# A change to a kernel

A Trainium2 kernel in Tile for eight cores. Each change is traced through the code before it is run; then its result is given, and at the end why.

## The inputs

From the reference program:

~~~python
D_MODEL = 2048
BATCH = 1
SEQ = 256
DEPTH = 1
MIX_WIDTH = D_MODEL
ATTN_HEAD_DIM = 128
ATTN_WIDTH = MIX_WIDTH // 2
ATTN_HEADS = ATTN_WIDTH // ATTN_HEAD_DIM
MOBA_BLOCK = 256
MOBA_TOPK = 3
MOBA_QCHUNK = 32
REL_BUCKETS = 32
REL_MAX_DIST = 128
SSM_WIDTH = MIX_WIDTH - ATTN_WIDTH
SSM_HEAD_DIM = 64
SSM_HEADS = SSM_WIDTH // SSM_HEAD_DIM
SSM_GROUPS = 2
SSM_HEADS_PER_GROUP = SSM_HEADS // SSM_GROUPS
SSM_STATE = 128
SSM_CONV = 4
SSM_CHUNK = 128
SSM_CONV_CH = SSM_WIDTH + 2 * SSM_GROUPS * SSM_STATE
IN_COLS = 3 * ATTN_WIDTH + SSM_WIDTH + SSM_CONV_CH + SSM_HEADS
FFN_HIDDEN = 256 * (-(-8 * D_MODEL // (3 * 256)))
FFN_CONV = 3
NORM_EPS = 1e-6
NEG = -1e30
kernel_name = 'hybrid_moba_ssd_convffn'
_drawn_inputs = setup_float32
def setup_float32(seed: int = 0) -> dict:
    key = jax.random.key(0)
    ks = jax.random.split(key, 18)
    f32 = jnp.float32
    def normal(k, shape, scale):
        return jax.random.normal(k, shape, f32) * scale
    def gain(k, width):
        return 1.0 + normal(k, (DEPTH, width), 0.02)
    x = normal(ks[0], (BATCH, SEQ, D_MODEL), 1.0)
    rel_bias = normal(ks[1], (REL_BUCKETS, ATTN_HEADS), 0.5)
    ln_mix_pre = gain(ks[2], D_MODEL)
    w_in = normal(ks[3], (DEPTH, D_MODEL, IN_COLS), D_MODEL ** -0.5)
    ssm_conv_w = normal(ks[4], (DEPTH, SSM_CONV, SSM_CONV_CH), SSM_CONV ** -0.5)
    ssm_conv_b = normal(ks[5], (DEPTH, SSM_CONV_CH), 0.02)
    dt0 = jnp.exp(jax.random.uniform(ks[6], (DEPTH, SSM_HEADS), f32, math.log(1e-3), math.log(1e-1)))
    dt_bias = dt0 + jnp.log(-jnp.expm1(-dt0))
    a_log = jnp.log(jax.random.uniform(ks[7], (DEPTH, SSM_HEADS), f32, 1.0, 16.0))
    d_skip = 1.0 + normal(ks[8], (DEPTH, SSM_HEADS), 0.1)
    ssm_norm_w = gain(ks[9], SSM_WIDTH)
    w_out = normal(ks[10], (DEPTH, MIX_WIDTH, D_MODEL), MIX_WIDTH ** -0.5)
    ln_mix_post = gain(ks[11], D_MODEL)
    ln_ffn_pre = gain(ks[12], D_MODEL)
    w_ffn_up = normal(ks[13], (DEPTH, D_MODEL, 2 * FFN_HIDDEN), D_MODEL ** -0.5)
    ffn_conv_w = normal(ks[14], (DEPTH, FFN_CONV, 2 * FFN_HIDDEN), FFN_CONV ** -0.5)
    ffn_conv_b = normal(ks[15], (DEPTH, 2 * FFN_HIDDEN), 0.02)
    w_ffn_down = normal(ks[16], (DEPTH, FFN_HIDDEN, D_MODEL), FFN_HIDDEN ** -0.5)
    ln_ffn_post = gain(ks[17], D_MODEL)
    return {'x': x, 'rel_bias': rel_bias, 'ln_mix_pre': ln_mix_pre, 'w_in': w_in,
            'ssm_conv_w': ssm_conv_w, 'ssm_conv_b': ssm_conv_b, 'dt_bias': dt_bias, 'a_log': a_log,
            'd_skip': d_skip, 'ssm_norm_w': ssm_norm_w, 'w_out': w_out, 'ln_mix_post': ln_mix_post,
            'ln_ffn_pre': ln_ffn_pre, 'w_ffn_up': w_ffn_up, 'ffn_conv_w': ffn_conv_w,
            'ffn_conv_b': ffn_conv_b, 'w_ffn_down': w_ffn_down, 'ln_ffn_post': ln_ffn_post}
def setup_float32(seed=0):
    import zlib
    import numpy as np
    out = dict(_drawn_inputs(seed))
    spreads = {}
    factors = {'ssm_norm_w': 3.671,
     'ln_mix_post': 3.532,
     'ln_ffn_pre': 3.511,
     'ffn_conv_b': 3.477,
     'ln_ffn_post': 4.892}
    for name, (base, spread) in spreads.items():
        noise = np.random.default_rng([zlib.crc32(name.encode()), seed]).standard_normal(out[name].shape)
        drawn = base * np.exp(spread * noise) if base else spread * noise
        out[name] = jnp.asarray(drawn.astype(out[name].dtype))
    for name, factor in factors.items():
        out[name] = (out[name] * factor).astype(out[name].dtype)
    return out
def setup_inputs():
    return {k: jnp.asarray(v).astype(jnp.bfloat16) for k, v in setup_float32(0).items()}
~~~

## The kernel

This version passes the check below.

~~~python
import math
import numpy as np
import ml_dtypes
import concourse.bass as bass
from concourse import mybir
from concourse.replica_groups import get_hbm_peer
BF = mybir.dt.bfloat16
F32 = mybir.dt.float32
AF = mybir.ActivationFunctionType
ALU = mybir.AluOpType
AX = mybir.AxisListType
A8 = ("core_a", "core_b", "hbm")
EPS = 1e-6
NEG = -1e30
RT = math.sqrt(2048.0)
RG = math.sqrt(512.0)
ALL = [list(range(8))]
def input_shard_spec():
    return {
        "w_out": (None, None, A8),
        "w_ffn_down": (None, None, A8),
        "ln_mix_post": (None, A8),
        "ln_ffn_post": (None, A8),
        "rel_bias": (None, A8),
        "dt_bias": (None, A8),
        "a_log": (None, A8),
        "d_skip": (None, A8),
        "ssm_norm_w": (None, A8),
    }
def _bucket_onehot():
    e = np.zeros((33, 512), np.float32)
    for i in range(511):
        rel = 255 - i
        if rel < 0:
            e[32, i] = 1.0
            continue
        if rel < 16:
            b = rel
        else:
            v = np.float32(math.log(np.float32(rel) / np.float32(16))) / np.float32(math.log(8.0)) * np.float32(16)
            b = min(16 + int(v), 31)
        e[b, i] = 1.0
    e[32, 511] = 1.0
    return e.astype(ml_dtypes.bfloat16)
def _consts():
    r = np.arange(128)
    ident = np.eye(128, dtype=np.float32)
    mask = np.where(r[None, :] < r[:, None], np.float32(NEG), np.float32(0))
    u = (r[:, None] <= r[None, :]).astype(np.float32)
    lst = (r[:, None] > r[None, :]).astype(np.float32)
    ca = np.concatenate([ident, mask], axis=1).astype(ml_dtypes.bfloat16)
    cb = np.concatenate([u, lst], axis=1).astype(ml_dtypes.bfloat16)
    return ca, cb
def kernel(tc, ins, outs):
    nc = tc.nc
    out = outs[0][0]
    x = ins["x"][0]
    w_in = ins["w_in"][0]
    w_out = ins["w_out"][0]
    w_up = ins["w_ffn_up"][0]
    w_dn = ins["w_ffn_down"][0]
    ca_np, cb_np = _consts()
    ca_d = nc.inline_tensor(ca_np, name="ca")
    cb_d = nc.inline_tensor(cb_np, name="cb")
    e_d = nc.inline_tensor(_bucket_onehot(), name="onehot")
    bias_d = nc.dram_tensor("bias_scr", [128, 512], BF)
    sp = nc.sync
    ET = mybir.EngineType
    pid = sp.snap(sp.partition_id())
    pidg = nc.gpsimd.snap(nc.gpsimd.partition_id())
    V, S, T, G = nc.vector, nc.scalar, nc.tensor, nc.gpsimd
    pidV = V.snap(V.partition_id())
    parV = V.snap(pidV % 2)
    parS = S.snap(S.partition_id() % 2)
    parT = T.snap(T.partition_id() % 2)
    SYNC = mybir.DependencyInfo(mybir.DependencyClass.Sync, mybir.DependencyReason.DATA)
    def mm(o, l, r, start, stop):
        return T.matmul(o, l, r, start=start, stop=stop, skip_group_check=True)
    def exchange(dst, src, t, **kw):
        with tc.collective(replica_groups=ALL, shared_outs=[dst], sems=1, stream=f"h{t}") as cc:
            (rs,) = cc.sems
            inc = cc.remote_dma_broadcast_einops(dst, src, remote_sem=rs, **kw)
            cc.wait_inc(rs, inc, acquire=[dst])
    def pair_exchange(rx, tx, name):
        with tc.collective(replica_groups=ALL, shared_outs=[rx[:]], sems=1, stream=name) as cc:
            for arm in tc.SwitchCoreId([ET.Pool], n=128):
                peer = get_hbm_peer(arm.pa)
                cc.remote_dma(
                    rx[:], tx[:], remote_sem=cc.sems[0], pid=peer.peer_pid, routing_id=peer.peer_routing_id, dma_engine_mask=peer.peer_dma_mask
                )
            cc.wait_inc(cc.sems[0], 16, acquire=[rx[:]])
    def together(*gens):
        gens = list(gens)
        while gens:
            for g in list(gens):
                if next(g, 1):
                    gens.remove(g)
    with tc.sbuf_pool(name="W", bufs=1) as W, tc.psum_pool(name="acc", bufs=5) as PA, tc.psum_pool(
        name="ps", bufs=3
    ) as PS, tc.manual_schedule(engines={ET.PE, ET.Activation, ET.DVE, ET.SP, ET.Pool}):
        keep = [tc.sbuf_pool(name=f"U{n}", bufs=n) for n in (2, 4, 7)]
        R2, R4, R7 = (p.__enter__() for p in keep)
        early = tc.sbuf_pool(name="E", bufs=1)
        E = early.__enter__()
        xt = E.tile([128, 2, 1024], BF, name="xt")
        wi = W.tile([128, 5, 8, 256], BF, name="wi")
        wbc = E.tile([128, 8, 2, 128], BF, name="wbc")
        wdt = E.tile([128, 8, 4], BF, name="wdt")
        xT = E.tile([128, 8, 256], BF, name="xT")
        junk = E.tile([128, 1024], BF, name="junk")
        wo = W.tile([128, 16, 256], BF, name="wo")
        wu = W.tile([128, 16, 2, 704], BF, name="wu")
        xf = W.tile([128, 2, 2048], BF, name="xf")
        ca = W.tile([128, 256], BF, name="ca_s")
        cb = E.tile([128, 256], BF, name="cb_s")
        cf = W.tile([128, 384], F32, name="cf_s")
        ones = W.tile([128, 256], BF, name="ones")
        eoh = E.tile([33, 512], BF, name="eoh")
        idb, maskn = ca[:, 0:128], ca[:, 128:256]
        idf, uf, lstf = cf[:, 0:128], cf[:, 128:256], cf[:, 256:384]
        mhalf = W.tile([128, 8], F32, name="mhalf")
        def rsqrt(dst, src):
            G.tensor_tensor(dst, src, mhalf[:, 0 : src.shape[1]], ALU.pow)
        xv = x.rearrange("(t p) d -> p t d", p=128)
        wv = w_in[bass.ds((pid % 2) * 1024, 1024), :].rearrange("(kb p) c -> p kb c", p=128)
        lnr = E.tile([8, 128], BF, name="lnr")
        nwr = W.tile([1, 128], BF, name="nwr")
        sp.dma_start(out=ca[:], in_=ca_d[:, :])
        for t in range(2):
            sp.dma_start(out=xt[:, t, :], in_=xv[:, t, bass.ds((pid % 2) * 1024, 1024)])
        sp.dma_start(out=lnr[:], in_=ins["ln_mix_pre"][0].rearrange("(kb p) -> kb p", p=128)[bass.ds((pid % 2) * 8, 8), :])
        def wseg(s):
            return sp.dma_start(out=wi[:, s, :, :], in_=wv[:, :, bass.ds((pid // 2) * 256 + 1024 * s, 256)])
        wseg(4)
        for g in range(2):
            sp.dma_start(out=wbc[:, :, g, :], in_=wv[:, :, bass.ds((pid // 4) * 128 + 5120 + 256 * g, 128)])
        sp.dma_start(out=wdt[:], in_=wv[:, :, bass.ds((pid // 2) * 4 + 5632, 4)])
        sp.dma_start(out=eoh[:], in_=e_d[:, :])
        sp.dma_start(out=cb[:], in_=cb_d[:, :])
        sp.dma_start(out=nwr[:], in_=ins["ssm_norm_w"][:, :])
        wseg(0)
        wseg(1)
        def warm(n):
            w = PA.tile([128, 256], F32, tag="acc")
            for i in range(n):
                mm(w[:], ones[:, 0:128], ones[:], i == 0, i == n - 1)
        def held(dma, *deps):
            for d in deps:
                tc.add_manual_dep(dma.ins, d.ins.name, SYNC, reason="hold the load back")
            return dma
        relb = W.tile([33, 1], BF, name="relb")
        V.memset(relb[:], NEG)
        V.memset(ones[:], 1.0)
        V.memset(mhalf[:], -0.5)
        dtb = W.tile([128, 2], BF, name="dtb")
        alg = W.tile([128, 2], BF, name="alg")
        dsk = W.tile([128, 2], BF, name="dsk")
        cw = E.tile([4, 3, 128], BF, name="cw")
        cbr = E.tile([1, 3, 128], BF, name="cbr")
        G.dma_start(out=alg[:], in_=ins["a_log"][0:1, :].to_broadcast([128, 2]))
        G.dma_start(out=dtb[:], in_=ins["dt_bias"][0:1, :].to_broadcast([128, 2]))
        G.dma_start(out=dsk[:], in_=ins["d_skip"][0:1, :].to_broadcast([128, 2]))
        G.dma_start(out=relb[0:32, :], in_=ins["rel_bias"][:, :])
        cwv = ins["ssm_conv_w"][0][:, 1024:1536].rearrange("k (g c) -> k g c", g=2)
        cbv = ins["ssm_conv_b"][:, 1024:1536].rearrange("k (g c) -> k g c", g=2)
        G.dma_start(out=cw[:, 0, :], in_=ins["ssm_conv_w"][0][:, bass.ds(pidg * 128, 128)])
        G.dma_start(out=cw[:, 1:3, :], in_=cwv[:, :, bass.ds((pidg // 4) * 128, 128)])
        G.dma_start(out=cbr[:, 0, :], in_=ins["ssm_conv_b"][:, bass.ds(pidg * 128, 128)])
        G.dma_start(out=cbr[:, 1:3, :], in_=cbv[:, :, bass.ds((pidg // 4) * 128, 128)])
        warm(18)
        early_r = tc.sbuf_pool(name="RE", bufs=3)
        R = early_r.__enter__()
        tx1 = E.tile([128, 396], F32, name="tx1f")
        tx2 = E.tile([128, 2, 128], BF, name="tx2")
        tx3 = E.tile([128, 2, 128], BF, name="tx3")
        tx4 = E.tile([128, 4, 128], BF, name="tx4")
        rx1 = E.tile([128, 396], F32, name="rx1")
        rx2 = E.tile([128, 2, 128], BF, name="rx2")
        rx3 = E.tile([128, 2, 128], BF, name="rx3")
        rx4 = E.tile([128, 4, 128], BF, name="rx4")
        tx1b = tx1[:, 0:384].bitcast(BF).rearrange("p (g f) -> p g f", g=3)
        rx1b = rx1[:, 0:384].bitcast(BF).rearrange("p (g f) -> p g f", g=3)
        raw = E.tile([128, 3, 260], BF, name="raw")
        scr = W.tile([1, 4], F32, name="scr")
        ssq0 = W.tile([128, 2], F32, name="ssq0")
        lnc = W.tile([128, 8], F32, name="lnc")
        V.memset(tx1[:, 384:396], 0.0)
        V.memset(raw[:, :, 0:3], 0.0)
        V.memset(scr[:], 0.0)
        for t in range(2):
            S.activation(junk[:], xt[:, t, :], AF.Square, accum_out=ssq0[:, t : t + 1])
        for kb in range(8):
            tp = PA.tile([128, 256], BF, tag="acc")
            for t in range(2):
                T.transpose(tp[:, 128 * t : 128 * t + 128], xt[:, t, 128 * kb : 128 * kb + 128], idb)
            if kb == 0:
                lnp = PS.tile([128, 8], BF, tag="ps")
                T.transpose(lnp[:], lnr[:], idb[0:8, 0:8])
                V.tensor_scalar(lnc[:], lnp[:], RT, None, ALU.mult)
            if kb in (3, 6):
                S.activation(xT[:, kb, :], tp[:], AF.Copy, scale=lnc[:, kb : kb + 1])
            else:
                V.tensor_scalar(xT[:, kb, :], tp[:], lnc[:, kb : kb + 1], None, ALU.mult)
        V.tensor_scalar(ssq0[:], ssq0[:], 1024 * EPS, None, ALU.add)
        V.tensor_copy(tx1[:, 384:386], ssq0[:])
        V.tensor_copy(xf[:, :, bass.ds(parV * 1024, 1024)], xt[:])
        aneg = W.tile([128, 2], F32, name="aneg")
        S.activation(aneg[:], alg[:], AF.Exp)
        S.activation(scr[:, 0:1], scr[:, 1:2], AF.Softplus)
        def proj(s):
            ps = PA.tile([128, 2, 256], F32, tag="acc")
            for h in range(2):
                for kb in range(8):
                    mm(ps[:, h, :], wi[:, s, kb, 128 * h : 128 * h + 128], xT[:, kb, :], h + kb == 0, kb == 7)
            return ps
        V.tensor_copy(cf[:, 128:384], cb[:])
        V.tensor_copy(cf[:, 0:128], idb)
        xs_ps = proj(4)
        S.activation(tx1b[:, 0:1, :], xs_ps[:, bass.ds(1 - parS, 1), :], AF.Copy)
        bc_ps = PA.tile([128, 2, 256], F32, tag="acc")
        for g in range(2):
            for kb in range(8):
                mm(bc_ps[:, g, :], wbc[:, kb, g, :], xT[:, kb, :], g + kb == 0, kb == 7)
        S.activation(tx1b[:, 1:3, :], bc_ps[:], AF.Copy)
        dt_ps = PS.tile([128, 2, 2, 2], F32, tag="ps")
        for t in range(2):
            for kb in range(8):
                mm(dt_ps[:, t, :, :].rearrange("p a b -> p (a b)"), xT[:, kb, 128 * t : 128 * t + 128], wdt[:, kb, :], kb == 0, kb == 7)
        dt_own = E.tile([128, 2, 2], F32, name="dt_own")
        V.tensor_copy(tx1[:, 386:390].rearrange("p (a o b) -> p a o b", a=2, o=1), dt_ps[:, :, bass.ds(1 - parV, 1), :])
        last1 = V.tensor_copy(dt_own[:].unsqueeze(2), dt_ps[:, :, bass.ds(parV, 1), :])
        pair_exchange(rx1, tx1, "p1")
        held(wseg(3), last1)
        wseg(2)
        cwp = PS.tile([128, 4, 4], BF, tag="ps")
        for g in range(3):
            T.transpose(cwp[:, g, :], cw[0:4, g, :], idb[0:4, 0:4])
        T.transpose(cwp[:, 3, 0:1], nwr[:], idb[0:1, 0:1])
        rlb = E.tile([33, 128], BF, name="rlb")
        V.tensor_copy(rlb[:], relb[:].to_broadcast([33, 128]))
        bp = PS.tile([128, 512], F32, tag="ps")
        mm(bp[:], rlb[:], eoh[:], True, True)
        brow = E.tile([128, 512], BF, name="brow")
        S.activation(brow[:], bp[:], AF.Copy)
        cwc = E.tile([128, 3, 4], F32, name="cwc")
        V.tensor_scalar(cwc[:], cwp[:, 0:3, :], 0.5, None, ALU.mult)
        nwc = W.tile([128, 1], F32, name="nwc")
        V.tensor_scalar(nwc[:], cwp[:, 3, 0:1], RG, None, ALU.mult)
        diag = E.tile([128, 12, 128], BF, name="diag")
        for g in range(3):
            for k in range(4):
                if g == 0:
                    S.activation(diag[:, 4 * g + k, :], idb, AF.Copy, scale=cwc[:, g, k : k + 1])
                else:
                    V.tensor_scalar(diag[:, 4 * g + k, :], idb, cwc[:, g, k : k + 1], None, ALU.mult)
        sp.dma_start(out=bias_d[:, :], in_=brow[:])
        fw = W.tile([4, 2, 704], BF, name="fw")
        for s in range(2):
            sp.dma_start(out=fw[0:3, s, :], in_=ins["ffn_conv_w"][0][:, bass.ds(pid * 704 + 5632 * s, 704)])
            sp.dma_start(out=fw[3:4, s, :], in_=ins["ffn_conv_b"][:, bass.ds(pid * 704 + 5632 * s, 704)])
        lnB = E.tile([128, 2, 256], BF, name="lnB")
        for i, n in enumerate(("ln_mix_post", "ln_ffn_post")):
            sp.dma_start(out=lnB[:, i, :], in_=ins[n][0:1, :].to_broadcast([128, 256]))
        lnr16 = W.tile([16, 128], BF, name="lnr16")
        sp.dma_start(out=lnr16[:], in_=ins["ln_ffn_pre"][0].rearrange("(kb p) -> kb p", p=128))
        bias = E.tile([128, 2, 256], BF, name="bias")
        bt = bias_d[:, :]
        def own(ps, rx):
            mm(ps[:, bass.ds(parT, 1), :].squeeze(1), idb, rx, False, True)
        r0 = W.tile([128, 2], F32, name="r0")
        r0s = W.tile([128, 2], F32, name="r0s")
        ssx = W.tile([128, 2], F32, name="ssx")
        dtr = W.tile([128, 2, 2], F32, name="dtr")
        dt = W.tile([128, 2, 2], F32, name="dt")
        dA = W.tile([128, 2, 2], F32, name="dA")
        qT = E.tile([128, 256], BF, name="qT")
        kT = E.tile([128, 256], BF, name="kT")
        vt = E.tile([128, 2, 128], BF, name="vt")
        zs = E.tile([128, 256], F32, name="zs")
        gz = E.tile([128, 256], F32, name="gz")
        thz = E.tile([128, 256], F32, name="thz")
        xbc = E.tile([128, 3, 256], BF, name="xbc")
        xdt = E.tile([128, 2, 2, 64], BF, name="xdt")
        ccol = W.tile([128, 8], F32, name="ccol")
        cbh = E.tile([1, 3, 128], BF, name="cbh")
        dskf = W.tile([128, 1], F32, name="dskf")
        loads, K4 = [], (0, 4, 8, 12)
        def paced(dma, depth, *deps):
            loads.append(held(dma, *deps, *(loads[-depth : len(loads) - depth + 1] if len(loads) >= depth else [])))
        def load_wo(k, *deps):
            wov = w_out.rearrange("(kb p) c -> p kb c", p=128)
            paced(sp.dma_start(out=wo[:, k : k + 4, :], in_=wov[:, k : k + 4, :]), 3, *deps)
        V.tensor_tensor(ssx[:], ssq0[:], rx1[:, 384:386], ALU.add)
        rsqrt(r0[:], ssx[:])
        V.tensor_tensor(dt_own[:], dt_own[:], rx1[:, 386:390].rearrange("p (a b) -> p a b", a=2), ALU.add)
        qk = [PA.tile([128, 2, 2, 128], F32, tag="acc", name="qk0")]
        zv = []
        def head_proj(ps, i, s, h, t, kbs=range(8)):
            for kb in kbs:
                mm(ps[:, i, h, :], wi[:, s, kb, 128 * h : 128 * h + 128], xT[:, kb, 128 * t : 128 * t + 128], i + h + kb == 0, False)
        def v_proj(ps, t, kbs=range(8)):
            for kb in kbs:
                mm(ps[:, 1].rearrange("p a b -> p (a b)"), xT[:, kb, 128 * t : 128 * t + 128], wi[:, 2, kb, :], False, kb == 7)
        def tx_copy(tx, ps):
            return S.activation(tx.unsqueeze(2), ps[:, :, bass.ds(1 - parS, 1), :], AF.Copy)
        head_proj(qk[0], 0, 0, 0, 0)
        head_proj(qk[0], 0, 0, 1, 0)
        head_proj(qk[0], 1, 1, 0, 0)
        head_proj(qk[0], 1, 1, 1, 0)
        r0p = PS.tile([128, 256], F32, tag="ps")
        for t in range(2):
            mm(r0p[:, 128 * t : 128 * t + 128], r0[:, t : t + 1].to_broadcast([128, 128]), idf, True, True)
        own(xs_ps, rx1b[:, 0, :])
        for g in range(2):
            mm(bc_ps[:, g, :], idb, rx1b[:, 1 + g, :], False, True)
        for t in range(2):
            V.scalar_tensor_tensor(dtr[:, t, :], dt_own[:, t, :], r0[:, t : t + 1], dtb[:], ALU.mult, ALU.add)
        V.tensor_scalar(cbh[:], cbr[:], 0.5, None, ALU.mult)
        V.tensor_scalar(aneg[:], aneg[:], -1.0, None, ALU.mult)
        last2 = tx_copy(tx2[:], qk[0])
        pair_exchange(rx2, tx2, "p2")
        r0row = E.tile([128, 256], F32, name="r0row")
        S.activation(r0row[:], r0p[:], AF.Copy)
        load_wo(0, last2)
        load_wo(4)
        for t in range(2):
            src = bass.AP(bt.tensor, 255 - 128 * t, [[511, 128], [1, 128 * (t + 1)]])
            sp.dma_start(out=bias[:, t, 0 : 128 * (t + 1)], in_=src)
        S.activation(dt[:], dtr[:], AF.Softplus)
        S.activation(scr[:, 2:3], scr[:, 1:2], AF.Tanh)
        for t in range(2):
            c_ = slice(3 + 128 * t, 131 + 128 * t)
            ts_ = slice(128 * t, 128 * t + 128)
            V.tensor_tensor(raw[:, 0:1, c_], xs_ps[:, bass.ds(parV, 1), ts_], r0row[:, ts_].unsqueeze(1), ALU.mult)
            V.tensor_tensor(raw[:, 1:3, c_], bc_ps[:, :, ts_], r0row[:, ts_].unsqueeze(1).to_broadcast([128, 2, 128]), ALU.mult)
            if t == 0:
                V.tensor_tensor(dA[:], dt[:], aneg[:].unsqueeze(1).to_broadcast([128, 2, 2]), ALU.mult)
        V.tensor_scalar(r0s[:], r0[:], 128.0**-0.5, None, ALU.mult)
        for h in range(2):
            V.tensor_copy(dskf[64 * h : 64 * h + 64, :], dsk[64 * h : 64 * h + 64, h : h + 1])
        def conv(t):
            cp = PS.tile([128, 3, 128], F32, tag="ps")
            for g in range(3):
                for k in range(4):
                    mm(cp[:, g, :], diag[:, 4 * g + k, :], raw[:, g, 128 * t + k : 128 * t + k + 128], g + k == 0, False)
                mm(cp[:, g, :], cbh[:, g, :], ones[0:1, 0:128], False, True)
            th = R.tile([128, 3, 128], F32, tag="th")
            S.activation(th[:], cp[:], AF.Tanh)
            yield
            V.scalar_tensor_tensor(xbc[:, :, 128 * t : 128 * t + 128], th[:], 1.0, cp[:], ALU.add, ALU.mult)
        pays, ends, pms = [], [], []
        ub = W.tile([128, 11, 258], BF, name="ub")
        V.memset(ub[:, :, 0:2], 0.0)
        gTs = [W.tile([128, 6, 128], BF, name=f"gT{t}") for t in range(2)]
        for t in range(2):
            V.memset(gTs[t][64:128, 5, :], 0.0)
        tm, xr = (wi[:, i].rearrange("p a b -> p (a b)") for i in (4, 0))
        hTs = [wi[:, i].rearrange("p a (u b) -> p (a u) b", u=2) for i in (1, 3)]
        wut = wi[:, 2].rearrange("p a (u b) -> p (a u) b", u=2)
        gms = [W.tile([128, 8, 262], BF, name=f"gm{t}") for t in range(2)]
        zv.append(PA.tile([128, 2, 2, 128], F32, tag="acc", name="zv0"))
        head_proj(zv[0], 0, 3, 0, 0)
        head_proj(zv[0], 0, 3, 1, 0)
        dA2 = dA[:].rearrange("p a b -> p (a b)")
        cpp = PS.tile([128, 8], F32, tag="ps")
        mm(cpp[:, 0:4], uf, dA2, True, True)
        mm(cpp[:, 4:8], lstf, dA2, True, True)
        V.tensor_scalar(ccol[:, 0:4], cpp[:, 0:4], -1.0, None, ALU.mult)
        V.tensor_copy(ccol[:, 4:8], cpp[:, 4:8])
        c0, c1 = conv(0), conv(1)
        next(c0)
        v_proj(zv[0], 0)
        last3 = tx_copy(tx3[:], zv[0])
        pair_exchange(rx3, tx3, "p3")
        together(c0)
        load_wo(8)
        load_wo(12)
        def second_half():
            qk.append(PA.tile([128, 2, 2, 128], F32, tag="acc", name="qk1"))
            for i in range(2):
                for h in range(2):
                    for half in (range(4), range(4, 8)):
                        head_proj(qk[1], i, i, h, 1, half)
                        yield
            tx_copy(tx4[:, 0:2, :], qk[1])
            zv.append(PA.tile([128, 2, 2, 128], F32, tag="acc", name="zv1"))
            for h in range(2):
                for half in (range(4), range(4, 8)):
                    head_proj(zv[1], 0, 3, h, 1, half)
                    yield
            for half in (range(4), range(4, 8)):
                v_proj(zv[1], 1, half)
                yield
            tx_copy(tx4[:, 2:4, :], zv[1])
            pair_exchange(rx4, tx4, "p4")
        def qk_lands(t, rx):
            ts_ = slice(128 * t, 128 * t + 128)
            for i in (1, 0):
                mm(qk[t][:, i, bass.ds(parT, 1), :].squeeze(1), idb, rx[:, i, :], False, True)
            V.tensor_tensor(kT[:, ts_].unsqueeze(1), qk[t][:, 1, bass.ds(parV, 1), :], r0row[:, ts_].unsqueeze(1), ALU.mult)
            V.tensor_copy(qT[:, ts_].unsqueeze(1), qk[t][:, 0, bass.ds(parV, 1), :])
        def steps(t):
            xp = PS.tile([128, 2, 64], BF, tag="ps")
            T.transpose(xp[:].rearrange("p a b -> p (a b)"), xbc[:, 0, 128 * t : 128 * t + 128], idb)
            V.tensor_tensor(xdt[:, t], xp[:], dt[:, t, :].unsqueeze(2).to_broadcast([128, 2, 64]), ALU.mult)
        def gate(t, rx):
            ts_ = slice(128 * t, 128 * t + 128)
            for i in range(2):
                mm(zv[t][:, i, bass.ds(parT, 1), :].squeeze(1), idb, rx[:, i, :], False, True)
            V.tensor_tensor(zs[:, ts_].unsqueeze(1), zv[t][:, 0, bass.ds(parV, 1), :], r0row[:, ts_].unsqueeze(1), ALU.mult)
            S.activation(thz[:, ts_], zs[:, ts_], AF.Tanh, scale=0.5)
            S.activation(vt[:, t : t + 1, :], zv[t][:, 1, bass.ds(parS, 1), :], AF.Copy, scale=r0[:, t : t + 1])
            yield
            V.scalar_tensor_tensor(gz[:, ts_], thz[:, ts_], 1.0, zs[:, ts_], ALU.add, ALU.mult)
        def attn(t, pay):
            nk = t + 1
            ts_ = slice(128 * t, 128 * t + 128)
            sps = PA.tile([128, 256], F32, tag="acc")
            mm(sps[:, 0 : 128 * nk], qT[:, ts_], kT[:, 0 : 128 * nk], True, True)
            yield
            lg = R.tile([128, 256], F32, tag="lg")
            L = lg[:, 0 : 128 * nk]
            V.scalar_tensor_tensor(L, sps[:, 0 : 128 * nk], r0s[:, t : t + 1], bias[:, t, 0 : 128 * nk], ALU.mult, ALU.add)
            nmx = R.tile([128, 1], F32, tag="nmx")
            V.tensor_reduce(nmx[:], L, AX.X, ALU.max, negate=True)
            pe = R.tile([128, 256], F32, tag="pe")
            sm = R.tile([128, 1], F32, tag="sm")
            S.activation(pe[:, 0 : 128 * nk], L, AF.Exp, bias=nmx[:], accum_out=sm[:])
            yield
            rc = R.tile([128, 1], F32, tag="rc")
            V.reciprocal(rc[:], sm[:])
            pn = R.tile([128, 256], BF, tag="pn")
            V.tensor_scalar(pn[:, 0 : 128 * nk], pe[:, 0 : 128 * nk], rc[:], None, ALU.mult)
            ptp = PS.tile([128, 256], BF, tag="ps")
            for j in range(nk):
                T.transpose(ptp[:, 128 * j : 128 * j + 128], pn[:, 128 * j : 128 * j + 128], idb)
            yield
            pt = R.tile([128, 256], BF, tag="pt")
            V.tensor_copy(pt[:, 0 : 128 * nk], ptp[:, 0 : 128 * nk])
            op = PA.tile([128, 128], F32, tag="acc")
            for j in range(nk):
                mm(op[:], vt[:, j, :], pt[:, 128 * j : 128 * j + 128], j == 0, j == nk - 1)
            yield
            ends.append(S.activation(pay[:, 0:128], op[:], AF.Copy))
        def ssd(t, pay):
            nk = t + 1
            ts_ = slice(128 * t, 128 * t + 128)
            mts = []
            for j in range(nk):
                rp = PS.tile([128, 3, 128], F32, tag="ps")
                for h in range(2):
                    mm(rp[:, h, :], dA[:, t, h : h + 1].to_broadcast([128, 128]), uf, True, j != t)
                    if j == t:
                        mm(rp[:, h, :], idb, maskn, False, True)
                mm(rp[:, 2, :], xbc[:, 1, 128 * j : 128 * j + 128], xbc[:, 2, ts_], True, True)
                ex = R.tile([128, 2, 128], F32, tag="ex")
                for h in range(2):
                    b = ccol[:, 2 * t + h : 2 * t + h + 1] if j == t else ccol[:, 4 + 2 * j + h : 5 + 2 * j + h]
                    S.activation(ex[:, h, :], rp[:, h, :], AF.Exp, bias=b)
                mt = R.tile([128, 2, 128], BF, tag="mt")
                mts.append((rp, ex, mt))
                yield
            yp = PS.tile([128, 128], F32, tag="ps")
            for j, (rp, ex, mt) in enumerate(mts):
                V.tensor_tensor(mt[:], ex[:], rp[:, 2, :].unsqueeze(1).to_broadcast([128, 2, 128]), ALU.mult)
                for h in range(2):
                    mm(yp[64 * h : 64 * h + 64, :], xdt[:, j, h, :], mt[:, h, :], j == 0, j == nk - 1)
            yield
            y1 = R.tile([128, 128], F32, tag="y1")
            V.scalar_tensor_tensor(y1[:], xbc[:, 0, ts_], dskf[:], yp[:], ALU.mult, ALU.add)
            y2 = R.tile([128, 128], F32, tag="y2")
            V.scalar_tensor_tensor(y2[:], y1[:], 0.5, gz[:, ts_], ALU.mult, ALU.mult)
            sq = R.tile([128, 128], BF, tag="sq")
            S.activation(sq[:], y2[:], AF.Square)
            V.tensor_scalar(pay[:, 128:256], y2[:], nwc[:], None, ALU.mult)
            qp = PS.tile([128, 1], F32, tag="ps")
            mm(qp[:], sq[:], ones[:, 0:1], True, True)
            yield
            pays.append(V.tensor_scalar(pay[:, 256:258].bitcast(F32), qp[:], 128 * EPS, None, ALU.add))
        def send_mixed(t, pay):
            gat = W.tile([128, 8, 258], BF, name=f"gat{t}")
            exchange(gat[:].bitcast(F32), pay[:].bitcast(F32), t, repeat="R p f -> S p R f")
            return gat
        uv = w_up.rearrange("(kb p) c -> p kb c", p=128)
        def load_up(s, co, n, k0, k1, *deps):
            return held(sp.dma_start(out=wu[:, k0:k1, s, co : co + n], in_=uv[:, k0:k1, bass.ds(pid * 704 + 5632 * s + co, n)]), *deps)
        ssg = W.tile([128, 2, 2], F32, name="ssg")
        rg = W.tile([128, 2, 2], F32, name="rg")
        def out_proj(t, gat):
            sp_ = PA.tile([128, 2, 256], F32, tag="acc")
            for g in range(2):
                for c in range(4):
                    mm(sp_[:, g, :], gat[:, 4 * g + c, 128:256], wo[:, 8 + 4 * g + c, :], c == 0, c == 3)
            yield
            V.tensor_reduce(ssg[:, t, :], gat[:].rearrange("p (g r) f -> p g r f", g=2)[:, :, :, 256:258].bitcast(F32).squeeze(3), AX.X, ALU.add)
            rsqrt(rg[:, t, :], ssg[:, t, :])
            yield
            ap_ = PA.tile([128, 256], F32, tag="acc")
            for c in range(8):
                mm(ap_[:], gat[:, c, 0:128], wo[:, c, :], c == 0, c == 7)
            yield
            a1 = R.tile([128, 256], F32, tag="a1")
            V.tensor_scalar(a1[:], sp_[:, 0, :], rg[:, t, 0:1], None, ALU.mult)
            a2 = R.tile([128, 256], F32, tag="a2")
            V.scalar_tensor_tensor(a2[:], sp_[:, 1, :], rg[:, t, 1:2], a1[:], ALU.mult, ALU.add)
            mx = R.tile([128, 256], F32, tag="mx")
            V.tensor_tensor(mx[:], ap_[:], a2[:], ALU.add)
            yield
            pm = W.tile([128, 262], BF, name=f"pm{t}")
            sc = pm[:, 256:262].bitcast(F32)
            jk = R.tile([128, 256], BF, tag="jk")
            S.activation(jk[:], mx[:], AF.Square, accum_out=sc[:, 0:1])
            V.tensor_tensor(pm[:, 0:256], mx[:], lnf[:, 0, :], ALU.mult)
            jk2 = R.tile([128, 256], BF, tag="jk2")
            S.activation(jk2[:], pm[:, 0:256], AF.Square, accum_out=sc[:, 1:2])
            jk3 = R.tile([128, 256], BF, tag="jk3")
            V.scalar_tensor_tensor(jk3[:], pm[:, 0:256], 2.0, xo[:, t, :], ALU.mult, ALU.mult, accum_out=sc[:, 2:3])
            pms.append(V.tensor_scalar(sc[:, 0:1], sc[:, 0:1], 256 * EPS, None, ALU.add))
            exchange(gms[t][:].bitcast(F32), pm[:].bitcast(F32), t, repeat="R p f -> S p R f")
            yield
        r1s = {}
        r2rows = [W.tile([128, 128], F32, name=f"r2row{t}") for t in range(2)]
        dgs = [W.tile([128, 128], BF, name=f"dg{t}") for t in range(2)]
        def mid_norm(t, gm):
            red = W.tile([128, 3], F32, name=f"red{t}")
            V.tensor_reduce(red[:], gm[:, :, 256:262].bitcast(F32).rearrange("p r f -> p f r"), AX.X, ALU.add)
            r1 = W.tile([128, 1], F32, name=f"r1_{t}")
            r2 = W.tile([128, 1], F32, name=f"r2_{t}")
            rsqrt(r1[:], red[:, 0:1])
            r1s[t] = r1
            hT = hTs[t]
            hps = []
            for c in range(4):
                hp = (PS if c % 2 else PA).tile([128, 4, 128], F32, tag="ps" if c % 2 else "acc", name=f"hp{t}{c}")
                hps.append(hp)
                for k in range(4):
                    mm(hp[:, k, :], xf[:, t, 512 * c + 128 * k : 512 * c + 128 * k + 128], idb, k == 0, False)
            yield
            V.tensor_scalar(dgs[t][:], idb, r1[:], None, ALU.mult)
            v = W.tile([128, 2], F32, name=f"v{t}")
            V.scalar_tensor_tensor(v[:, 0:1], red[:, 1:2], r1[:], red[:, 2:3], ALU.mult, ALU.add)
            V.scalar_tensor_tensor(v[:, 1:2], v[:, 0:1], r1[:], ssx[:, t : t + 1], ALU.mult, ALU.add)
            V.tensor_scalar(v[:, 1:2], v[:, 1:2], 2048 * EPS, None, ALU.max)
            rsqrt(r2[:], v[:, 1:2])
            for c, hp in enumerate(hps):
                for k in range(4):
                    mm(hp[:, k, :], gm[:, 2 * c + k // 2, 128 * (k % 2) : 128 * (k % 2) + 128], dgs[t][:], False, True)
                if c % 2:
                    k4 = slice(4 * c, 4 * c + 4)
                    V.tensor_tensor(hT[:, k4, :], hp[:], lnpre[:, k4].unsqueeze(2).to_broadcast([128, 4, 128]), ALU.mult)
                else:
                    for k in range(4):
                        kb = 4 * c + k
                        S.activation(hT[:, kb, :], hp[:, k, :], AF.Copy, scale=lnpre[:, kb : kb + 1])
            yield
            r2p = PS.tile([128, 128], F32, tag="ps")
            mm(r2p[:], r2[:].to_broadcast([128, 128]), idf, True, True)
            S.activation(r2rows[t][:], r2p[:], AF.Copy)
        gs = {}
        def up(t, hT, order):
            gT = gTs[t]
            cv = {}
            def finish(m):
                c2 = cv[m]
                if m < 5:
                    ge = R7.tile([128, 128], BF, tag="ge")
                    S.activation(ge[:], c2[:], AF.Gelu_apprx_tanh)
                    cv[m] = ge
                elif m < 10:
                    V.tensor_tensor(gT[:, m - 5, :], cv[m - 5][:], c2[:], ALU.mult)
                    if m == 7:
                        ga = L_.tile([128, 8, 384], BF, name=f"ga{t}")
                        gs[t] = [ga]
                        exchange(ga[:], gT[:, 0:3, :].rearrange("p m k -> p (m k)"), t, repeat="R p f -> S p R f")
                else:
                    ge = R7.tile([128, 128], BF, tag="ge")
                    S.activation(ge[0:64, :], c2[0][0:64, :], AF.Gelu_apprx_tanh)
                    V.tensor_tensor(gT[0:64, 5, :], ge[0:64, :], c2[1][:], ALU.mult)
            def taps(m, c0):
                c1 = R2.tile([128, 128], F32, tag="c1")
                V.scalar_tensor_tensor(c1[:], ub[:, m, 1 + 128 * t : 129 + 128 * t], fwc[:, m, 1:2], c0[:], ALU.mult, ALU.add)
                c2 = R4.tile([128, 128], F32, tag="c2")
                if m < 10:
                    V.scalar_tensor_tensor(c2[:], ub[:, m, 128 * t : 128 + 128 * t], fwc[:, m, 0:1], c1[:], ALU.mult, ALU.add)
                    cv[m] = c2
                else:
                    c3 = R2.tile([64, 128], F32, tag="c3")
                    for s, o in ((0, c2[0:64, :]), (1, c3[:])):
                        pr = slice(64 * s, 64 * s + 64)
                        V.scalar_tensor_tensor(o, ub[pr, m, 128 * t : 128 + 128 * t], fwc[pr, m, 0:1], c1[pr, :], ALU.mult, ALU.add)
                    cv[m] = (c2, c3)
            prev, done = None, None
            for m in order:
                up_ = PA.tile([128, 128], F32, tag="acc")
                for kb in range(16):
                    if m < 10:
                        w = wu[:, kb, m // 5, 128 * (m % 5) : 128 * (m % 5) + 128]
                    else:
                        w = wut[:, kb, :]
                    mm(up_[:], w, hT[:, kb, :], kb == 0, kb == 15)
                yield
                V.tensor_tensor(ub[:, m, 2 + 128 * t : 130 + 128 * t], up_[:], r2rows[t][:], ALU.mult)
                c0 = R2.tile([128, 128], F32, tag="c0")
                S.activation(c0[:], ub[:, m, 2 + 128 * t : 130 + 128 * t], AF.Identity, scale=fwc[:, m, 2:3], bias=fwc[:, m, 3:4])
                if prev is not None:
                    taps(*prev)
                if done is not None:
                    finish(done)
                done = prev[0] if prev else None
                prev = (m, c0)
            taps(*prev)
            finish(done)
            finish(prev[0])
            gb = L_.tile([128, 8, 384], BF, name=f"gb{t}")
            exchange(gb[:], gT[:, 3:6, :].rearrange("p m k -> p (m k)"), t, repeat="R p f -> S p R f")
            gs[t].append(gb)
        pay0 = W.tile([128, 258], BF, name="pay0")
        pay1 = W.tile([128, 258], BF, name="pay1")
        def feed(s, co, n, ks, depth, *deps):
            for k in ks:
                paced(load_up(s, co, n, k, k + 4), depth, *deps)
        for t in range(2):
            o = (1 - pid % 2) * 1024
            paced(sp.dma_start(out=xf[:, t, bass.ds(o, 1024)], in_=xv[:, t, bass.ds(o, 1024)]), 3)
        feed(0, 0, 256, K4, 3)
        feed(1, 0, 256, K4[:2], 2)
        a0, s0, a1, s1 = attn(0, pay0), ssd(0, pay0), attn(1, pay1), ssd(1, pay1)
        h1 = second_half()
        qk_lands(0, rx2)
        next(s0)
        next(a0)
        next(a0)
        steps(0)
        next(h1)
        next(h1)
        next(h1)
        next(s0)
        next(h1)
        z0 = gate(0, rx3)
        next(z0)
        next(h1)
        next(h1)
        next(a0)
        next(h1)
        together(z0)
        next(a0)
        next(h1)
        next(s0)
        next(h1)
        next(h1)
        together(a0, s0)
        g0 = send_mixed(0, pay0)
        feed(0, 256, 448, K4[:3], 2, pays[0], ends[0])
        next(h1)
        next(h1)
        next(h1)
        lnf = W.tile([128, 2, 256], F32, name="lnf")
        V.tensor_scalar(lnf[:], lnB[:], RT, None, ALU.mult)
        xo = W.tile([128, 2, 256], BF, name="xo")
        V.tensor_copy(xo[:], xf[:, :, bass.ds(pidV * 256, 256)])
        o0 = out_proj(0, g0)
        next(o0)
        next(o0)
        next(o0)
        next(h1)
        next(o0)
        together(h1)
        together(o0)
        next(c1)
        together(c1)
        feed(0, 256, 448, K4[3:], 2, pms[0])
        feed(1, 0, 256, K4[2:], 3)
        feed(1, 256, 448, K4, 2)
        fwp = PS.tile([128, 11, 4], BF, tag="ps")
        for m in range(5):
            for s in range(2):
                T.transpose(fwp[:, 5 * s + m, :], fw[:, s, 128 * m : 128 * m + 128], idb[0:4, 0:4])
        for s in range(2):
            T.transpose(fwp[64 * s : 64 * s + 64, 10, :], fw[:, s, 640:704], idb[0:4, 0:4])
        fwc = W.tile([128, 11, 4], F32, name="fwc")
        V.tensor_copy(fwc[:], fwp[:])
        lpp = PS.tile([128, 16], BF, tag="ps")
        T.transpose(lpp[:], lnr16[:], idb[0:16, 0:16])
        lnpre = W.tile([128, 16], F32, name="lnpre")
        V.tensor_scalar(lnpre[:], lpp[:], RT, None, ALU.mult)
        steps(1)
        next(s1)
        next(s1)
        qk_lands(1, rx4)
        next(a1)
        n0, u0 = mid_norm(0, gms[0]), up(0, hTs[0], [0, 1, 2, 3, 4, 5, 6, 7, 8, 9, 10])
        next(n0)
        next(a1)
        next(s1)
        next(n0)
        next(u0)
        together(n0)
        z1 = gate(1, rx4[:, 2:4, :])
        next(z1)
        next(a1)
        S.activation(scr[:, 3:4], scr[:, 1:2], AF.Gelu_apprx_tanh)
        next(u0)
        together(z1)
        next(a1)
        next(s1)
        next(u0)
        together(a1, s1)
        g1 = send_mixed(1, pay1)
        early_r.__exit__(None, None, None)
        early.__exit__(None, None, None)
        late = tc.sbuf_pool(name="L", bufs=1, reuse_waits="tile")
        L_ = late.__enter__()
        wd = L_.tile([128, 8, 6, 256], BF, name="wd")
        late_r1 = tc.sbuf_pool(name="L1", bufs=1, reuse_waits="tile")
        R1 = late_r1.__enter__()
        late_r = tc.sbuf_pool(name="LR", bufs=2, reuse_waits="tile")
        R = late_r.__enter__()
        def residual(t, r1, gm):
            x1 = R1.tile([128, 2048], F32, name=f"x1_{t}")
            for c in range(4):
                cs = slice(512 * c, 512 * c + 512)
                V.scalar_tensor_tensor(
                    x1[:, cs].rearrange("p (r f) -> p r f", r=2), gm[:, 2 * c : 2 * c + 2, 0:256], r1[:],
                    xf[:, t, cs].rearrange("p (r f) -> p r f", r=2), ALU.mult, ALU.add,
                )
            return x1
        def down(t, g):
            ga, gb = g
            dp = PA.tile([128, 256], F32, tag="acc")
            n = 0
            for m in range(6):
                K = 128 if m < 5 else 64
                src = ga if m < 3 else gb
                for c in range(8):
                    mm(dp[:], src[0:K, c, 128 * (m % 3) : 128 * (m % 3) + 128], wd[0:K, c, m, :], n == 0, n == 47)
                    n += 1
            pf = W.tile([128, 258], BF, name=f"pf{t}")
            jk = R.tile([128, 256], BF, tag="jk")
            S.activation(jk[:], dp[:], AF.Square, accum_out=pf[:, 256:258].bitcast(F32))
            V.tensor_tensor(pf[:, 0:256], dp[:], lnf[:, 1, :], ALU.mult)
            V.tensor_scalar(pf[:, 256:258].bitcast(F32), pf[:, 256:258].bitcast(F32), 256 * EPS, None, ALU.add)
            gf = L_.tile([128, 8, 258], BF, name=f"gf{t}")
            exchange(gf[:].bitcast(F32), pf[:].bitcast(F32), t, repeat="R p f -> S p R f")
            return gf
        def final(t, gf, x1):
            red = R.tile([128, 1], F32, tag="redf")
            V.tensor_reduce(red[:], gf[:, :, 256:258].bitcast(F32).squeeze(2), AX.X, ALU.add)
            r3 = R.tile([128, 1], F32, tag="r3")
            rsqrt(r3[:], red[:])
            oc = (tm, xr)[t]
            def piece(c):
                cs = slice(512 * c, 512 * c + 512)
                two = lambda ap: ap.rearrange("p (r f) -> p r f", r=2)
                if c < 3:
                    V.scalar_tensor_tensor(two(oc[:, cs]), gf[:, 2 * c : 2 * c + 2, 0:256], r3[:], two(x1[:, cs]), ALU.mult, ALU.add)
                else:
                    fo = hTs[t].rearrange("p a b -> p (a b)")[:, 0:1024].bitcast(F32)
                    S.activation(two(fo), gf[:, 2 * c : 2 * c + 2, 0:256], AF.Copy, scale=r3[:])
                    G.tensor_tensor(oc[:, cs], fo, x1[:, cs], ALU.add)
                sp.dma_start(out=out[128 * t : 128 * t + 128, cs], in_=oc[:, cs])
            piece(0)
            piece(1)
            yield
            piece(2)
            piece(3)
        o1, n1 = out_proj(1, g1), mid_norm(1, gms[1])
        next(u0)
        next(u0)
        next(o1)
        next(o1)
        next(o1)
        next(o1)
        next(u0)
        together(o1)
        wdv = w_dn.rearrange("(c r) d -> r c d", c=8)
        for m in range(6):
            K = 128 if m < 5 else 64
            paced(sp.dma_start(out=wd[0:K, :, m, :], in_=wdv[128 * m : 128 * m + K, :, :]), 2, pms[1])
        for _ in range(3):
            next(u0)
        next(n1)
        for s in range(2):
            V.tensor_copy(wut[:, :, 64 * s : 64 * s + 64], wu[:, :, s, 640:704])
        next(u0)
        next(u0)
        next(n1)
        together(u0)
        together(n1)
        together(up(1, hTs[1], [0, 5, 1, 6, 2, 7, 3, 8, 4, 9, 10]))
        x10 = residual(0, r1s[0], gms[0])
        f0 = down(0, gs[0])
        x11 = residual(1, r1s[1], gms[1])
        n0 = final(0, f0, x10)
        next(n0)
        f1 = down(1, gs[1])
        together(n0)
        together(final(1, f1, x11))
        late_r.__exit__(None, None, None)
        late_r1.__exit__(None, None, None)
        late.__exit__(None, None, None)
        for p in reversed(keep):
            p.__exit__(None, None, None)
~~~

## The check

Each version is built for the chip and then run in the instruction-level simulator with its race detector on. The run must end, and the outputs must be finite and agree with the reference within bounds. A version can fail by a data race, a semaphore race, a deadlock, NaN or inf, wrong values, a read of memory that it has not written, or a refusal by the build. The simulator fills memory that was never written with NaN and refuses most reads of bytes that still belong to an earlier tile. Tile gives a tile its slot at its first write; tiles of one tag take their slots in the order in which the code first writes them, while other ready work may be reordered; a deadlock over slots is found when the kernel is built.

## Change 1, to the kernel above

~~~diff
--- before.py
+++ after.py
@@ -344,6 +344,7 @@
                 for k in range(4):
                     mm(cp[:, g, :], diag[:, 4 * g + k, :], raw[:, g, 128 * t + k : 128 * t + k + 128], g + k == 0, False)
                 mm(cp[:, g, :], cbh[:, g, :], ones[0:1, 0:128], False, True)
+            yield
             th = R.tile([128, 3, 128], F32, tag="th")
             S.activation(th[:], cp[:], AF.Tanh)
             yield
@@ -368,6 +369,7 @@
         V.tensor_scalar(ccol[:, 0:4], cpp[:, 0:4], -1.0, None, ALU.mult)
         V.tensor_copy(ccol[:, 4:8], cpp[:, 4:8])
         c0, c1 = conv(0), conv(1)
+        next(c0)
         next(c0)
         v_proj(zv[0], 0)
         last3 = tx_copy(tx3[:], zv[0])
@@ -522,19 +524,20 @@
         r2rows = [W.tile([128, 128], F32, name=f"r2row{t}") for t in range(2)]
         dgs = [W.tile([128, 128], BF, name=f"dg{t}") for t in range(2)]
         def mid_norm(t, gm):
+            hT = hTs[t]
+            hps = []
+            for c in range(4):
+                hp = (PS if c == 1 else PA).tile([128, 4, 128], F32, tag="ps" if c == 1 else "acc", name=f"hp{t}{c}")
+                hps.append(hp)
+                for k in range(4):
+                    mm(hp[:, k, :], xf[:, t, 512 * c + 128 * k : 512 * c + 128 * k + 128], idb, k == 0, False)
+            yield
             red = W.tile([128, 3], F32, name=f"red{t}")
             V.tensor_reduce(red[:], gm[:, :, 256:262].bitcast(F32).rearrange("p r f -> p f r"), AX.X, ALU.add)
             r1 = W.tile([128, 1], F32, name=f"r1_{t}")
             r2 = W.tile([128, 1], F32, name=f"r2_{t}")
             rsqrt(r1[:], red[:, 0:1])
             r1s[t] = r1
-            hT = hTs[t]
-            hps = []
-            for c in range(4):
-                hp = (PS if c % 2 else PA).tile([128, 4, 128], F32, tag="ps" if c % 2 else "acc", name=f"hp{t}{c}")
-                hps.append(hp)
-                for k in range(4):
-                    mm(hp[:, k, :], xf[:, t, 512 * c + 128 * k : 512 * c + 128 * k + 128], idb, k == 0, False)
             yield
             V.tensor_scalar(dgs[t][:], idb, r1[:], None, ALU.mult)
             v = W.tile([128, 2], F32, name=f"v{t}")
@@ -623,7 +626,7 @@
             o = (1 - pid % 2) * 1024
             paced(sp.dma_start(out=xf[:, t, bass.ds(o, 1024)], in_=xv[:, t, bass.ds(o, 1024)]), 3)
         feed(0, 0, 256, K4, 3)
-        feed(1, 0, 256, K4[:2], 2)
+        feed(1, 0, 256, K4, 3)
         a0, s0, a1, s1 = attn(0, pay0), ssd(0, pay0), attn(1, pay1), ssd(1, pay1)
         h1 = second_half()
         qk_lands(0, rx2)
@@ -650,10 +653,7 @@
         next(h1)
         together(a0, s0)
         g0 = send_mixed(0, pay0)
-        feed(0, 256, 448, K4[:3], 2, pays[0], ends[0])
-        next(h1)
-        next(h1)
-        next(h1)
+        together(h1)
         lnf = W.tile([128, 2, 256], F32, name="lnf")
         V.tensor_scalar(lnf[:], lnB[:], RT, None, ALU.mult)
         xo = W.tile([128, 2, 256], BF, name="xo")
@@ -662,15 +662,12 @@
         next(o0)
         next(o0)
         next(o0)
-        next(h1)
-        next(o0)
-        together(h1)
+        next(c1)
         together(o0)
-        next(c1)
+        feed(0, 256, 448, K4, 2, pms[0])
+        feed(1, 256, 448, K4, 2)
+        qk_lands(1, rx4)
         together(c1)
-        feed(0, 256, 448, K4[3:], 2, pms[0])
-        feed(1, 0, 256, K4[2:], 3)
-        feed(1, 256, 448, K4, 2)
         fwp = PS.tile([128, 11, 4], BF, tag="ps")
         for m in range(5):
             for s in range(2):
@@ -683,29 +680,29 @@
         T.transpose(lpp[:], lnr16[:], idb[0:16, 0:16])
         lnpre = W.tile([128, 16], F32, name="lnpre")
         V.tensor_scalar(lnpre[:], lpp[:], RT, None, ALU.mult)
+        next(a1)
         steps(1)
         next(s1)
         next(s1)
-        qk_lands(1, rx4)
         next(a1)
-        n0, u0 = mid_norm(0, gms[0]), up(0, hTs[0], [0, 1, 2, 3, 4, 5, 6, 7, 8, 9, 10])
+        next(s1)
+        n0, u0 = mid_norm(0, gms[0]), up(0, hTs[0], [0, 1, 5, 6, 2, 7, 3, 8, 4, 9, 10])
+        z1 = gate(1, rx4[:, 2:4, :])
+        next(z1)
+        next(n0)
+        S.activation(scr[:, 3:4], scr[:, 1:2], AF.Gelu_apprx_tanh)
+        next(a1)
+        together(z1)
         next(n0)
         next(a1)
         next(s1)
         next(n0)
+        together(a1, s1)
+        g1 = send_mixed(1, pay1)
         next(u0)
         together(n0)
-        z1 = gate(1, rx4[:, 2:4, :])
-        next(z1)
-        next(a1)
-        S.activation(scr[:, 3:4], scr[:, 1:2], AF.Gelu_apprx_tanh)
         next(u0)
-        together(z1)
-        next(a1)
-        next(s1)
         next(u0)
-        together(a1, s1)
-        g1 = send_mixed(1, pay1)
         early_r.__exit__(None, None, None)
         early.__exit__(None, None, None)
         late = tc.sbuf_pool(name="L", bufs=1, reuse_waits="tile")
@@ -779,6 +776,7 @@
         for _ in range(3):
             next(u0)
         next(n1)
+        next(n1)
         for s in range(2):
             V.tensor_copy(wut[:, :, 64 * s : 64 * s + 64], wu[:, :, s, 640:704])
         next(u0)
~~~

### Trace

1. The diff by hunk.
 - `conv`: a `yield` after the matmuls, before `th`. PS tile `cp`, R tag `th`.
 - `next(c0)` twice.
 - `mid_norm`: transposing matmuls of `xf` go first, then a new `yield`, then `red`/`r1`. Three `hp` go to PA and one (c == 1) to PS; formerly two and two.
 - `feed(1, 0, 256, K4, 3)` replaces the two-load form.
 - The held `feed(0, 256, 448, K4[:3], ...)` goes; `together(h1)` now precedes `out_proj(0)`.
 - `next(c1)` falls inside `o0`; the feeds follow `together(o0)`; `qk_lands(1, rx4)` moves up.
 - `a1`, `s1`, `z1`, `n0`, `u0` are reordered; the `up(0)` order becomes 0,1,5,6,2,7,3,8,4,9,10; `send_mixed(1)` precedes the first `next(u0)`.
 - A second `next(n1)`.

2. Generator counts: does any bare `next` run off an end?
 - `conv` now yields twice. `c0` gets two and `together`; `c1` gets one and `together`.
 - `second_half` yields 8 + 4 + 2 = 14; `h1` gets 10 bare calls, then `together`.
 - `out_proj` yields 5; `o0` gets 3.
 - `attn` yields 4; `a1` gets 4.
 - `ssd(1)` yields 2 + 1 + 1 = 4; `s1` gets 2 + 1 + 1.
 - `mid_norm` yields 3; `n0` gets 3 and `n1` gets 2 + 1.
 - No StopIteration arises.

3. Names and first writes. `lnpre`, `fwc` and `lnf` are assigned before `n0`, `u0` and `o0` use them. `pms[0]` is appended in the fourth stretch of `out_proj(0)`, and `together(o0)` precedes `feed(0, 256, 448, K4, 2, pms[0])`, so the index exists.

4. Are all of `wu`'s bytes loaded? s=0 columns 0:256 and 256:704, s=1 columns 0:256 and 256:704, each over k = 0,4,8,12. That is 16 loads before `up` is first traced. `paced` picks one earlier load: with depth 3 and len n, `loads[-3 : n-2]` is a single element, issued earlier on SP. The `pms[0]` wait holds SP in order, but `bias`, `xf` and the `wo` loads that `out_proj(0)` reads stand ahead of it. No cycle with SP.

5. `conv(1)`: its PS tile is live from `next(c1)` to `together(c1)`. Between them stand the rest of `o0` (no PS tile after its third step; it has none at all), feeds and `qk_lands(1)`. One of three slots is used. `xbc[:, :, 128:256]` is written by `together(c1)` before `steps(1)` and `next(s1)` read it.

6. PA slots (five), live tiles in traced order.
 - `zv0` ends at `next(z0)`. `qk1` opens in `h1`, then `op` of `a0`, then `zv1`: three live. `together(a0, s0)` ends `op`.
 - `out_proj(0)` adds `sp_` and `ap_`: `qk1`, `zv1`, `sp_`, `ap_` = 4. Both new ones end in `together(o0)`.
 - `qk_lands(1, rx4)` ends `qk1`. `sps` of `a1`: with `zv1`, 2. `sps` ends at the second `next(a1)`.
 - `next(z1)` ends `zv1`; the `zs` and `vt` work reads it there.
 - First `next(n0)`: three `hp`. Fourth `next(a1)`: `op`, 4 live. Third `next(n0)` ends the `hp`s; `together(a1, s1)` ends `op`. Then one `up_` at a time.
 Even if slots rotate strictly, sequence `qk0, zv0, sps, qk1, op, zv1, sp_, ap_, sps, hp, hp, hp, op, up_` puts each tile on the one five before: `sps` on `qk1`, the second `hp` on `zv1`, all ended earlier in the text. No slot wait points forward.

7. PS slots (three). `rp` j=0, `rp` j=1, then `yp`: at most 3 live; the `mt` products end both `rp`. `hp` c=1 joins `yp` = 2; `ptp` at the third `next(a1)` = 3. Is a fourth asked for before one ends? The fourth `next(a1)` copies `ptp` out; the fourth `next(s1)` reads `yp` into `y1` before `qp` is written. So `hp`, `qp` = 2. The third `next(n0)` ends `hp`, then `r2p` comes. With the old two-and-two split the count would have reached four here; the move of c=3 to PA is what keeps it at three.

8. Second half, t=1. `next(n1)` opens three PA `hp` beside one live `up_` = 4. Each of the next two `next(u0)` reads the old `up_` into `ub` before it writes another: never above 5. The third `next(n1)` ends the `hp`s. It waits for `gms[1]`, whose exchange was traced in `o1`, already complete.

9. PSUM accumulation in `hp`. The Skill's PSUM page says a start clears the bits of the whole bank in the quadrants written, and later matmuls overwrite where the bit is clear. Only k == 0 starts; k = 1..3 overwrite disjoint columns; the later `gm` matmuls add with start False. The bank belongs to `hp` throughout, so the longer gap adds no clear in between. The read choice `if c % 2` sends c=3 to DVE out of a PA bank, legal for either pool.

10. `xf` before `red`: the matmuls read all 2048 columns. One half comes from `V.tensor_copy(xf[...])`, the other from the paced `xf` loads ahead of the feeds. Both are written. `hTs[0]` is `wi[:, 1]`; its last weights read is `qk1` in `h1`, finished before `n0`.

11. The new `up(0)` order. `finish` lags two places. finish(5) needs `cv[0]` gelu'd: 0 is finished two places sooner. finish(6) follows finish(1), finish(7) follows finish(2), 8 follows 3, 9 follows 4. `if m == 7` sends `gT[:, 0:3]`: 5 and 6 are finished before 7. `gT[:, 3:6]` goes after `finish(prev[0])`. Tags `ge` (7), `c2` (4), `c0`/`c1` (2) are consumed at least as soon as before.

12. Does `ga` need `L_` before it exists? Index 5 (m=7) is finished while index 7 is processed, which is the ninth `next(u0)`. Three calls precede the `L` pool; calls four to nine follow it. `L_` is bound. `wut` is filled before call ten, and m=10's matmuls run in call eleven.

13. `r2rows[0]`: the first `next(u0)` stops after its matmuls; `together(n0)` writes the row; the second `next(u0)` reads it. Right order.

14. Attention 1: `sps` needs `kT[:, 0:256]` and `qT` of t=1, written by `qk_lands(0, rx2)` and `qk_lands(1, rx4)`, both above `next(a1)`. `vt[:, 1]` comes from `next(z1)`, before the fourth `next(a1)`. `gz` of t=1 comes from `together(z1)`, before `y2` in the fourth `next(s1)`.

15. Pool and exchanges. The order is `gat0`, `p4`, `rg` rsqrt, `gm0`, `r1`, `r2`, `gat1`, `gm1`, `ga0`, `r1` of t=1, `gb0`. It is the same on every core, and each send reads data traced above it. `p4` sends only what came from `qk1`/`zv1`, and what stands ahead of it on Pool is traced above it, so a peer cannot be waiting on a later step. Each stream `h0`, `h1` keeps its sequence. Could `ga` land in old E bytes? Every E reader stands before `early.__exit__`, and `reuse_waits="tile"` is unchanged.

16. E and early R uses after the exit: `a1`, `s1`, `z1`, `qk_lands(1)` are all done by `send_mixed(1)`; `u0` uses only R2, R4, R7 and W. SBUF sizes do not change.

17. Weighing: no count, slot or first write fails. The riskiest new access is the early `hp` group held across `a1` and `s1`; it closes at `(PS if c == 1 else PA)` with PS at three and PA at four. Forecast: the version passes. The remaining doubt is the builder's handling of the collectives, which the printed lines do not show.

Verdict before the run: it passes the check (chance of passing: 88 in 100).

### Result

The version passed the check.

## Why change 1 passed

A near version deadlocked:

~~~text
concourse.bass_interp.DeadlockException: Deadlock detected!
Tile ptp_1327 (needed by I-1328, InstMatmult from kernel.py::438) is waiting for a slot of tag 'ps' of pool 'ps' (bufs=3); all of that tag's slots are held by hp01_1307, hp03_1317, yp_1290.
If the tiles on a line above must be live at the same time, raise bufs= for their tag or give some of them another tag.
Core 0, ins I-1329, InstMatmult from kernel.py::438 deadlocked waiting for instruction I-1328, InstMatmult from kernel.py::438 to start in instruction I-1329
Core 0, ins I-1337, InstTensorCopy from kernel.py::441 deadlocked waiting for instruction I-1328, InstMatmult from kernel.py::438 to complete in instruction I-1337
[cut]
~~~

From that version to this one:

~~~diff
--- before.py
+++ after.py
@@ -528,5 +528,5 @@
             hps = []
             for c in range(4):
-                hp = (PS if c % 2 else PA).tile([128, 4, 128], F32, tag="ps" if c % 2 else "acc", name=f"hp{t}{c}")
+                hp = (PS if c == 1 else PA).tile([128, 4, 128], F32, tag="ps" if c == 1 else "acc", name=f"hp{t}{c}")
                 hps.append(hp)
                 for k in range(4):
~~~

The place where this could most easily break is tag `ps` of the three-slot pool, inside the reordered stretch. The third `next(s1)` writes `yp`. The first `next(n0)` then writes the `hp` tiles, and the third `next(a1)` writes `ptp`. With `(PS if c == 1 else PA)` only one `hp` joins `yp`, so `ptp` is the third tile and gets a slot.

The near version's line `(PS if c % 2 else PA)` put two `hp` tiles there. Its message says so: `ptp_1327` waits while `hp01_1307`, `hp03_1317` and `yp_1290` hold all three slots. By the code, none could be freed first. The two `hp` tiles are last read by DVE in the third `next(n0)`, after matmuls there that are traced behind the `ptp` transposes on the same engine. `yp` is read into `y1` in the fourth `next(s1)`, behind the DVE copy of `ptp`. That copy is likely I-1337, which waits for I-1328.

The old split stood safely in the passing kernel because its second `next(n0)` finished the `hp` tiles before the third `next(a1)` wrote `ptp`. The third `hp` now in the five-slot pool fits: `zv1` was read by `next(z1)` before, so three `hp` and `op` make four. That Tile refuses a waiting cycle comes from the message; the order comes from the code.

On a chip. No chip run of this version is shown, and a pass in the simulator leaves that open.

The trace in hindsight. The forecast was right and for the right cause. Step 7 decided it: it counted `yp`, one `hp` and `ptp` as three, and said the old split would reach four, which is exactly the near version's message. Step 6 closed the other pool with four of five.

A false step: step 3 says `pms[0]` is appended "in the fourth stretch of `out_proj(0)`". Four yields stand before that line, after the `sp_` matmuls, `rsqrt`, the `ap_` matmuls and `mx`, so it is the fifth stretch. The conclusion stands, since `together(o0)` runs all of them before the feed. Step 16 is wrong that `u0` uses only R2, R4, R7 and W: `up` also takes `ga` and `gb` from `L_`, but only in calls after that pool is opened, so its conclusion holds too. The order listed in step 15 leaves out the `rg` and `r2` rsqrt of t=1, which are the same on every core as well.

The doubt in step 17 about the builder's handling of the collectives is settled for this check.

To carry over. When generator steps are reordered so that a tile group stays open across other work, recount each pool tag at every first write in the new order, and check that some holder can reach its last use without waiting for the write that needs the slot.
